# A change to a kernel

A Trainium2 kernel in Tile. Each change is traced through the code before it is run; then its result is given, and at the end why.

## The inputs

From the reference program:

~~~python
D_MODEL = 1024
BATCH = 1
SEQ = 512
DEPTH = 2
N_MIXERS = 4
HEAD_DIM = 64
N_HEADS_GROUP = D_MODEL // (N_MIXERS * HEAD_DIM)
GROUP_WIDTH = N_HEADS_GROUP * HEAD_DIM
MIX_WIDTH = N_MIXERS * GROUP_WIDTH
Q_BLK = 128
GRID_W = 64
NA_ROWS = 8
NA_COLS = 16
DIFF_QK_DIM = HEAD_DIM // 2
DIL_PATTERNS = ((128, 1), (512, 4), (2048, 16))
MLA_Q_RANK = D_MODEL // 4
MLA_KV_RANK = D_MODEL // 8
MLA_NOPE = HEAD_DIM
MLA_ROPE = HEAD_DIM // 2
MLA_V = HEAD_DIM
ROPE_THETA = 10000.0
T5_BUCKETS = 32
T5_MAX_DIST = 1024
T5_HEADS = 2 * N_HEADS_GROUP
D_FF = ((8 * D_MODEL + 3 * 256 - 1) // (3 * 256)) * 256
IN_WIDTH = 9 * GROUP_WIDTH + MLA_Q_RANK + MLA_KV_RANK + MLA_ROPE
EPS = 1e-6
kernel_name = 'hybrid_parallel_heads_encoder'
_drawn_inputs = setup_inputs
def setup_inputs(seed: int = 0) -> dict:
    key = jax.random.key(seed)
    ks = jax.random.split(key, 17)
    H = N_HEADS_GROUP
    def nrm(k, shape, scale):
        return jax.random.normal(k, shape, jnp.float32) * scale
    return {
        'x': nrm(ks[0], (BATCH, SEQ, D_MODEL), 1.0),
        'attn_norm': 1.0 + nrm(ks[1], (DEPTH, D_MODEL), 0.05),
        'w_in': nrm(ks[2], (DEPTH, D_MODEL, IN_WIDTH), D_MODEL ** -0.5),
        'na_rpb': nrm(ks[3], (DEPTH, H, 2 * NA_ROWS - 1, 2 * NA_COLS - 1), 0.1),
        'diff_lambda': nrm(ks[4], (DEPTH, 4, DIFF_QK_DIM), 0.1),
        'diff_subln': 1.0 + nrm(ks[5], (DEPTH, HEAD_DIM), 0.05),
        'mla_q_norm': 1.0 + nrm(ks[6], (DEPTH, MLA_Q_RANK), 0.05),
        'w_uq': nrm(ks[7], (DEPTH, MLA_Q_RANK, H * (MLA_NOPE + MLA_ROPE)), MLA_Q_RANK ** -0.5),
        'mla_kv_norm': 1.0 + nrm(ks[8], (DEPTH, MLA_KV_RANK), 0.05),
        'w_ukv': nrm(ks[9], (DEPTH, MLA_KV_RANK, H * (MLA_NOPE + MLA_V)), MLA_KV_RANK ** -0.5),
        't5_table': nrm(ks[10], (T5_BUCKETS, T5_HEADS), 0.1),
        'w_o': nrm(ks[11], (DEPTH, MIX_WIDTH, D_MODEL), MIX_WIDTH ** -0.5),
        'ffn_norm': 1.0 + nrm(ks[12], (DEPTH, D_MODEL), 0.05),
        'w_gate': nrm(ks[13], (DEPTH, D_MODEL, D_FF), D_MODEL ** -0.5),
        'w_up': nrm(ks[14], (DEPTH, D_MODEL, D_FF), D_MODEL ** -0.5),
        'w_down': nrm(ks[15], (DEPTH, D_FF, D_MODEL), D_FF ** -0.5),
        'final_norm': 1.0 + nrm(ks[16], (D_MODEL,), 0.05),
    }
def setup_inputs(seed=0):
    import zlib
    import numpy as np
    out = dict(_drawn_inputs(seed))
    spreads = {}
    factors = {'na_rpb': 5.962, 'mla_q_norm': 8.0, 'mla_kv_norm': 8.0}
    for name, (base, spread) in spreads.items():
        noise = np.random.default_rng([zlib.crc32(name.encode()), seed]).standard_normal(out[name].shape)
        drawn = base * np.exp(spread * noise) if base else spread * noise
        out[name] = __import__('jax').numpy.asarray(drawn.astype(out[name].dtype))
    for name, factor in factors.items():
        out[name] = (out[name] * factor).astype(out[name].dtype)
    return out
~~~

## The kernel

This version passes the check below.

~~~python
import math
from contextlib import ExitStack
import numpy as np
import concourse.bass as bass
import concourse.tile as tile
from concourse import mybir
from concourse.masks import make_identity
from concourse._compat import with_exitstack
F32 = mybir.dt.float32
F32R = mybir.dt.float32r
AF = mybir.ActivationFunctionType
ALU = mybir.AluOpType
AX = mybir.AxisListType
PSUM = bass.MemoryType.PSUM
P = 128
D = 1024
S = 512
NL = 2
KD = D // P
DFF = 2816
KF = DFF // P
EPS = 1e-6
BIG = 3.0e38
SLAB = 1024
SEL0, SEL1 = 576, 640
G_ATT, G_FFN, G_FIN, G_MQ, G_MKV, G_SUB = 0, 16, 32, 40, 44, 46
G_N = 48
IN_D, IN_C, IN_B, IN_A = 0, 3, 9, 15
N_IN = 21
@with_exitstack
def tile_encoder(ctx, tc, xT, gains, lamv, w_in, w_kr, w_uq, w_ukv, w_o, w_gu, w_dn,
                 t5, na_in, na_ed, onehot, crow, rope, sel, na_mask, na_emask, out):
    nc = tc.nc
    pool = lambda name, **k: ctx.enter_context(tc.tile_pool(name=name, bufs=1, **k))
    cst = pool("cst")
    wts = pool("wts")
    ps = pool("ps", space=PSUM)
    drm = pool("drm", space=bass.MemoryType.DRAM)
    def acc_bank(nm):
        return ps.tile([P, 512], F32, tag="acc", name=nm, bufs=3)
    def stat_bank(nm):
        return ps.tile([P, 512], F32, tag="tp", name=nm, bufs=2)
    x = []
    for k in range(KD):
        t = cst.tile([P, S], F32, name=f"x{k}")
        nc.sync.dma_start(t, xT[:, k, :])
        x.append(t)
    gn = cst.tile([P, G_N], F32, name="gn")
    nc.sync.dma_start(gn, gains)
    ident = cst.tile([P, P], F32, name="ident")
    make_identity(nc, ident)
    ones = cst.tile([P, P], F32, name="ones")
    nc.vector.memset(ones, 1.0)
    mhalf = cst.tile([P, 8], F32, name="mhalf")
    nc.vector.memset(mhalf, -0.5)
    hblk = cst.tile([P, 2], F32, name="hblk")
    nc.vector.memset(hblk, 0.0)
    nc.vector.memset(hblk[0:64, 0:1], 1.0)
    nc.vector.memset(hblk[64:128, 1:2], 1.0)
    def slab(src, n, lo_eng, nm):
        raw = wts.tile([P, SLAB], F32, tag="raw", name=f"raw_{nm}", bufs=3)
        nc.sync.dma_start(raw[:, :n], src)
        hi = wts.tile([P, SLAB], F32R, tag="whi", name=f"whi_{nm}", bufs=2)
        lo = wts.tile([P, SLAB], F32R, tag="wlo", name=f"wlo_{nm}", bufs=2)
        nc.scalar.copy(hi[:, :n], raw[:, :n])
        lo_eng.tensor_tensor(lo[:, :n], raw[:, :n], hi[:, :n].bitcast(F32), op=ALU.subtract)
        return hi, lo
    def split(hi, lo, src, hi_eng=None):
        nc.scalar.copy(hi, src)
        nc.vector.tensor_tensor(lo, src, hi.bitcast(F32), op=ALU.subtract)
    def dense(pt, w, xs, wcol, first=True, last=True, n=None):
        whi, wlo = w
        nk = len(xs)
        for k in range(nk):
            nc.tensor.matmul(pt, whi[:, k, wcol], xs[k][:, 0, :], start=first and k == 0, stop=False)
            nc.tensor.matmul(pt, whi[:, k, wcol], xs[k][:, 1, :], start=False, stop=False)
        for k in range(nk):
            nc.tensor.matmul(pt, wlo[:, k, wcol], xs[k][:, 0, :], start=False, stop=last and k == nk - 1)
    def norm_inputs(gcol, nm):
        hs = []
        acc = cst.tile([P, S], F32, tag="ssq", name=f"ssq_{nm}", bufs=1)
        for k in range(KD):
            h = cst.tile([P, 2, S], F32R, tag="h", name=f"h_{nm}{k}", bufs=8)
            g = gn[:, gcol + k : gcol + k + 1]
            nc.scalar.activation(h[:, 0, :], x[k], AF.Copy, scale=g)
            nc.vector.scalar_tensor_tensor(h[:, 1, :], x[k], g, h[:, 0, :].bitcast(F32),
                                           op0=ALU.mult, op1=ALU.subtract)
            hs.append(h)
        for k in range(KD):
            if k == 0:
                nc.scalar.activation(acc, x[k], AF.Square)
            else:
                sq = cst.tile([P, S], F32, tag="sq", name=f"sq_{nm}{k}", bufs=2)
                nc.scalar.activation(sq, x[k], AF.Square)
                nc.gpsimd.tensor_tensor(acc, acc, sq, op=ALU.add)
        return hs, acc
    def inv_rms(sums, n, nm):
        pt = stat_bank(f"ms_{nm}")
        for c in range(4):
            for i, t in enumerate(sums):
                nc.tensor.matmul(pt[:, c : c + 1], t[:, c * P : (c + 1) * P], ones[:, :1],
                                 start=i == 0, stop=i == len(sums) - 1)
        col = cst.tile([P, 4], F32, tag="col", name=f"col_{nm}", bufs=4)
        nc.vector.tensor_scalar(col, pt[:, :4], 1.0 / n, EPS, op0=ALU.mult, op1=ALU.add)
        r = cst.tile([P, 4], F32, tag="rcol", name=f"rcol_{nm}", bufs=4)
        nc.gpsimd.tensor_tensor(r, col, mhalf[:, :4], op=ALU.pow)
        dg = cst.tile([P, 4, P], F32, tag="sq", name=f"dg_{nm}", bufs=2)
        nc.vector.tensor_tensor(dg, ident.unsqueeze(1).to_broadcast([P, 4, P]),
                                r.unsqueeze(2).to_broadcast([P, 4, P]), op=ALU.mult)
        pb = stat_bank(f"bc_{nm}")
        nc.tensor.matmul(pb, ones, dg.rearrange("p a b -> p (a b)"), start=True, stop=True)
        bc = cst.tile([P, S], F32, tag="bc", name=f"bc_{nm}", bufs=3)
        nc.scalar.copy(bc, pb)
        return r, bc
    hs, ssq = norm_inputs(G_ATT, "a0")
    selr = []
    for i, n in enumerate((SEL0, SEL1)):
        t = wts.tile([P, SLAB], F32, tag="raw", name=f"raw_sel{i}", bufs=3)
        nc.sync.dma_start(t[:, :n], sel[:, i * SEL0 : i * SEL0 + n])
        d = cst.tile([P, n], F32R, name=f"sel{i}")
        nc.gpsimd.tensor_scalar(d, t[:, :n], 1.0, 1.0, op0=ALU.mult, op1=ALU.mult)
        selr.append(d)
    def spread(pt, s, order, src):
        step, off = ((128, 64), (160, 32))[order]
        w = selr[order]
        nc.tensor.matmul(pt, w[:, step * s + off : step * s + off + P], src[:, 0, :], start=True, stop=False)
        nc.tensor.matmul(pt, w[:, step * s : step * s + P], src[:, 1, :], start=False, stop=True)
    emask = cst.tile([P, 2], F32, name="emask")
    nc.sync.dma_start(emask, na_emask)
    nmask = cst.tile([P, 2, P], F32, name="nmask")
    nc.sync.dma_start(nmask, na_mask)
    tab = cst.tile([32, 8], F32, name="tab")
    nc.sync.dma_start(tab, t5)
    oh = wts.tile([32, SLAB], F32, tag="raw", name="oh", bufs=3)
    nc.sync.dma_start(oh, onehot)
    cr = wts.tile([8, SLAB], F32, tag="raw", name="cr", bufs=3)
    nc.sync.dma_start(cr, crow)
    tb = drm.tile([8, SLAB], F32, name="tb")
    for i in range(2):
        pt = acc_bank(f"t5_{i}")
        c = slice(i * 512, (i + 1) * 512)
        nc.tensor.matmul(pt[:8], tab, oh[:, c], start=True, stop=True)
        tbs = cst.tile([8, 512], F32, tag="sq", name=f"tbs{i}", bufs=2)
        nc.vector.scalar_tensor_tensor(tbs, pt[:8], -1.0, cr[:, c], op0=ALU.mult, op1=ALU.add)
        nc.sync.dma_start(tb[:, c], tbs)
    lv = cst.tile([P, NL, 4, 32], F32, name="lv")
    nc.sync.dma_start(lv, lamv.partition_broadcast(P))
    nlam = []
    for l in range(NL):
        init = 0.8 - 0.6 * math.exp(-0.3 * l)
        sm = cst.tile([P, 2], F32, name=f"lsum{l}")
        junk = cst.tile([P, 32], F32, name=f"ljunk{l}")
        for j in range(2):
            nc.vector.tensor_tensor(junk, lv[:, l, 2 * j, :], lv[:, l, 2 * j + 1, :], op=ALU.mult)
            nc.vector.tensor_reduce(sm[:, j : j + 1], junk, axis=AX.X, op=ALU.add)
        le = cst.tile([P, 2], F32, name=f"lexp{l}")
        nc.scalar.activation(le, sm, AF.Exp)
        nl = cst.tile([P, 1], F32, name=f"nlam{l}")
        nc.vector.tensor_tensor(nl, le[:, 1:2], le[:, 0:1], op=ALU.subtract)
        nc.vector.tensor_scalar(nl, nl, -init, None, op0=ALU.add)
        nlam.append(nl)
    def attention(l, hs, ssq, pl):
        r_col, r_bc = inv_rms([ssq], D, f"at{l}")
        wi = lambda i: w_in[l, i]
        k8 = lambda w, c: tuple(t.rearrange("p (k c) -> p k c", c=c) for t in w)
        ALL = slice(0, P)
        def st_tile(nm):
            return pl.tile([P, 2, S], F32R, tag="st", name=f"{nm}_{l}", bufs=9)
        def in_tile(i, nm):
            w = k8(slab(wi(i), SLAB, nc.gpsimd, f"{nm}{l}"), P)
            pt = acc_bank(f"ip_{nm}{l}")
            dense(pt, w, hs, ALL)
            return pt
        def tmp(nm):
            return pl.tile([P, S], F32, tag="qf", name=f"{nm}_{l}", bufs=4)
        def pair_q(qf, nm):
            q = st_tile(f"qs_{nm}")
            nc.scalar.copy(q[0:64, 0, :], qf[0:64])
            nc.scalar.copy(q[64:128, 1, :], qf[64:128])
            nc.vector.tensor_tensor(q[64:128, 0, :], qf[0:64], q[0:64, 0, :].bitcast(F32), op=ALU.subtract)
            nc.vector.tensor_tensor(q[0:64, 1, :], qf[64:128], q[64:128, 1, :].bitcast(F32), op=ALU.subtract)
            return q
        def pair_k(kf, nm):
            ks = []
            for h in range(2):
                k = st_tile(f"ks_{nm}{h}")
                a, b = slice(64 * h, 64 * h + 64), slice(64 - 64 * h, 128 - 64 * h)
                nc.scalar.copy(k[a, 0, :], kf[a])
                nc.scalar.copy(k[b, 0, :], kf[a])
                nc.vector.tensor_tensor(k[a, 1, :], kf[a], k[a, 0, :].bitcast(F32), op=ALU.subtract)
                nc.gpsimd.tensor_tensor(k[b, 1, :], kf[a], k[a, 0, :].bitcast(F32), op=ALU.subtract)
                ks.append(k)
            return ks
        def scaled(pt, sc, bc, nm):
            t = tmp(nm)
            nc.vector.scalar_tensor_tensor(t, pt, sc, bc, op0=ALU.mult, op1=ALU.mult)
            return t
        def v_tokens(lhs, rhs, nk, col, nm):
            vh = pl.tile([P, 4, 256], F32R, tag="v", name=f"vh_{nm}{l}", bufs=4)
            vl = pl.tile([P, 4, 256], F32R, tag="v", name=f"vl_{nm}{l}", bufs=4)
            for c2 in range(2):
                pt = acc_bank(f"v_{nm}{l}{c2}")
                for cc in range(2):
                    c = 2 * c2 + cc
                    o = pt[:, cc * 256 : (cc + 1) * 256]
                    t = slice(c * P, (c + 1) * P)
                    for k in range(nk):
                        whi, wlo = rhs(k)
                        nc.tensor.matmul(o, lhs[k][:, 0, t], whi, start=k == 0, stop=False)
                        nc.tensor.matmul(o, lhs[k][:, 0, t], wlo, start=False, stop=False)
                        nc.tensor.matmul(o, lhs[k][:, 1, t], whi, start=False, stop=k == nk - 1)
                    nc.scalar.activation(vh[:, c, :], o, AF.Copy, scale=col[:, c : c + 1])
                    nc.vector.scalar_tensor_tensor(vl[:, c, :], o, col[:, c : c + 1], vh[:, c, :].bitcast(F32),
                                                   op0=ALU.mult, op1=ALU.subtract)
            return vh, vl
        def in_values(i, nm):
            wa = k8(slab(wi(i), SLAB, nc.gpsimd, f"v{nm}a{l}"), 256)
            wb = k8(slab(wi(i + 1), SLAB, nc.gpsimd, f"v{nm}b{l}"), 256)
            rhs = lambda k: tuple(t[:, k % 4, :] for t in (wa if k < 4 else wb))
            return v_tokens(hs, rhs, KD, r_col, nm)
        mix = {}
        def mix_tile(m, p):
            mix[m, p] = pl.tile([P, 2, S], F32R, tag="mix", name=f"mix{m}{p}_{l}", bufs=4)
            return mix[m, p]
        def soft(sc, bias, n, nm):
            mx = pl.tile([P, 1], F32, tag="mx", name=f"mx_{nm}", bufs=6)
            e = pl.tile([P, S], F32, tag="E", name=f"e_{nm}", bufs=4)
            den = pl.tile([P, 1], F32, tag="den", name=f"den_{nm}", bufs=6)
            if bias is None:
                nc.vector.tensor_reduce(mx, sc, axis=AX.X, op=ALU.min)
                src = sc
            else:
                src = e[:, :n]
                nc.vector.tensor_tensor_reduce(out=src, in0=sc, in1=bias, scale=1.0, scalar=BIG,
                                               op0=ALU.add, op1=ALU.min, accum_out=mx)
            nc.scalar.activation(e[:, :n], src, AF.Exp, bias=mx, scale=-1.0, accum_out=den)
            rd = pl.tile([P, 1], F32, tag="rd", name=f"rd_{nm}", bufs=6)
            nc.vector.reciprocal(rd, den)
            return e, rd
        def score_bank(nm):
            return ps.tile([P, 512], F32, tag="sc", name=f"sc_{nm}", bufs=2)
        def transposed(e, dst, lo, pos):
            tp = ps.tile([P, 512], F32, tag="tp", name="tp", bufs=2)
            for j in range(4):
                nc.tensor.transpose(tp[:, j * P : (j + 1) * P], e[:, j * P : (j + 1) * P], ident)
            tv = tp.rearrange("p (j q) -> p j q", j=4)
            nc.scalar.copy(dst[:, :, pos], tv)
            nc.vector.tensor_tensor(lo[:, :, pos], tv, dst[:, :, pos].bitcast(F32), op=ALU.subtract)
        def attend(unit, v, m, p, fin):
            vh, vl = v
            for hh in range(2):
                nm = f"{m}{p}{hh}{l}"
                pv = ps.tile([P, 512], F32, tag="pv", name=f"pv_{nm}", bufs=1)
                for qp in range(2):
                    th = pl.tile([P, 4, 256], F32R, tag="PT", name=f"th_{nm}{qp}", bufs=4)
                    tl = pl.tile([P, 4, 256], F32R, tag="PT", name=f"tl_{nm}{qp}", bufs=4)
                    for qq in range(2):
                        e = unit(hh, 2 * qp + qq, f"{nm}{qp}{qq}")
                        transposed(e, th, tl, slice(qq * P, (qq + 1) * P))
                    o = pv[:, qp * 256 : (qp + 1) * 256]
                    vs = slice(p * P, (p + 1) * P)
                    for j in range(4):
                        nc.tensor.matmul(o, vh[:, j, vs], th[:, j, :], start=j == 0, stop=False)
                        nc.tensor.matmul(o, vh[:, j, vs], tl[:, j, :], start=False, stop=False)
                        nc.tensor.matmul(o, vl[:, j, vs], th[:, j, :], start=False, stop=j == 3)
                fin(hh, pv)
        def plain_fin(m, p):
            mt = mix_tile(m, p)
            def fin(hh, pv):
                r = slice(64 * hh, 64 * hh + 64)
                split(mt[r, 0, :], mt[r, 1, :], pv[r])
            return fin
        def d_inputs():
            sums, cqs = [], []
            for i in range(2):
                pt = in_tile(IN_D + i, f"cq{i}")
                cqf = pl.tile([P, S], F32, tag="qf", name=f"cq{i}_{l}", bufs=4)
                nc.vector.tensor_tensor(cqf, pt, r_bc, op=ALU.mult)
                sq = cst.tile([P, S], F32, tag="sq", name=f"cqs{i}_{l}", bufs=2)
                nc.scalar.activation(sq, cqf, AF.Square)
                sums.append(sq)
                cqs.append(cqf)
            pt = in_tile(IN_D + 2, "ckv")
            ckf = pl.tile([P, S], F32, tag="qf", name=f"ckv_{l}", bufs=4)
            nc.vector.tensor_tensor(ckf, pt, r_bc, op=ALU.mult)
            sq = cst.tile([P, S], F32, tag="sq", name=f"cks_{l}", bufs=2)
            nc.scalar.activation(sq, ckf, AF.Square)
            _, fq = inv_rms(sums, 256, f"q{l}")
            ropeT = pl.tile([P, 2, S], F32, tag="st", name=f"rope_{l}", bufs=9)
            nc.sync.dma_start(ropeT, rope)
            w = k8(slab(w_kr[l], 512, nc.gpsimd, f"kr{l}"), 64)
            pt = acc_bank(f"kr{l}")
            dense(pt[:64], w, hs, slice(0, 64))
            ka = tmp("kra")
            kb = tmp("krb")
            nc.vector.tensor_tensor(ka[:32], pt[0:32], ropeT[0:32, 0, :], op=ALU.mult)
            nc.vector.tensor_tensor(kb[:32], pt[32:64], ropeT[32:64, 1, :], op=ALU.mult)
            nc.vector.tensor_tensor(ka[:32], ka[:32], kb[:32], op=ALU.add)
            nc.vector.tensor_tensor(ka[:32], ka[:32], r_bc[:32], op=ALU.mult)
            kr = pl.tile([P, S], F32R, tag="kr", name=f"krs_{l}", bufs=1)
            nc.scalar.copy(kr[0:32], ka[0:32])
            nc.scalar.copy(kr[64:96], ka[0:32])
            nc.vector.tensor_tensor(kr[32:64], ka[0:32], kr[0:32].bitcast(F32), op=ALU.subtract)
            nc.vector.tensor_tensor(kr[96:128], ka[0:32], kr[0:32].bitcast(F32), op=ALU.subtract)
            fkc, fk = inv_rms([sq], 128, f"kv{l}")
            def normed(srcs, g0, nm):
                o = []
                for i, s in enumerate(srcs):
                    t = pl.tile([P, 2, S], F32R, tag="st", name=f"cn_{nm}{i}_{l}", bufs=9)
                    g = gn[:, g0 + i : g0 + i + 1]
                    nc.scalar.activation(t[:, 0, :], s, AF.Copy, scale=g)
                    nc.vector.scalar_tensor_tensor(t[:, 1, :], s, g, t[:, 0, :].bitcast(F32),
                                                   op0=ALU.mult, op1=ALU.subtract)
                    o.append(t)
                return o
            cn = normed(cqs, G_MQ + 2 * l, "q")
            kn = normed([ckf], G_MKV + l, "k")
            return cn, kn, fq, fk, fkc, kr, ropeT
        def d_project(dn):
            cn, kn, fq, fk, fkc, kr, ropeT = dn
            sc = -(96.0 ** -0.5)
            wq = k8(slab(w_uq[l], SLAB, nc.gpsimd, f"uq{l}"), 512)
            qs, kss = [], []
            wk = k8(slab(w_ukv[l], 512, nc.gpsimd, f"ukv{l}"), 512)
            for p in range(2):
                pt = acc_bank(f"uq{p}{l}")
                dense(pt, wq, cn, slice(p * P, (p + 1) * P))
                qs.append(pair_q(scaled(pt, sc, fq, f"qn{p}"), f"d{p}"))
                pt = acc_bank(f"uk{p}{l}")
                dense(pt, wk, kn, slice(p * P, (p + 1) * P))
                kss.append(pair_k(scaled(pt, 1.0, fk, f"kn{p}"), f"d{p}"))
            v = v_tokens(kn, lambda k: tuple(t[:, 0, 256:512] for t in wk), 1, fkc, "d")
            ra = pl.tile([P, S], F32, tag="qf", name=f"ra_{l}", bufs=4)
            rb = pl.tile([P, S], F32, tag="qf", name=f"rb_{l}", bufs=4)
            for i, t in enumerate((ra, rb)):
                pt = acc_bank(f"ur{i}{l}")
                dense(pt, wq, cn, slice((2 + i) * P, (3 + i) * P))
                nc.vector.scalar_tensor_tensor(t, pt, sc, ropeT[:, i, :], op0=ALU.mult, op1=ALU.mult)
            nc.vector.tensor_tensor(ra, ra, rb, op=ALU.add)
            nc.vector.tensor_tensor(ra, ra, fq, op=ALU.mult)
            rn = pl.tile([P, 2, S], F32R, tag="st", name=f"rn_{l}", bufs=9)
            split(rn[:, 0, :], rn[:, 1, :], ra)
            qr = []
            for hp in range(2):
                t = pl.tile([P, 2, S], F32R, tag="st", name=f"qr{hp}_{l}", bufs=9)
                for hh in range(2):
                    h = 2 * hp + hh
                    pt = acc_bank(f"qr{h}{l}")
                    spread(pt, h, 0, rn)
                    nc.scalar.copy(t[:, hh, :], pt)
                qr.append(t)
            return qs, kss, qr, kr, v
        def d_attend(p, prj):
            qs, kss, qr, kr, v = prj
            def unit(hh, qb, nm):
                sc = score_bank(nm)
                t = slice(qb * P, (qb + 1) * P)
                nc.tensor.matmul(sc, qs[p][:, hh, t], kss[p][hh][:, 0, :], start=True, stop=False)
                nc.tensor.matmul(sc, qs[p][:, hh, t], kss[p][hh][:, 1, :], start=False, stop=False)
                nc.tensor.matmul(sc, qr[p][:, hh, t], kr, start=False, stop=True)
                e, rd = soft(sc, None, S, nm)
                nc.gpsimd.tensor_scalar(e, e, rd, 1.0, op0=ALU.mult, op1=ALU.mult)
                return e
            attend(unit, v, 3, p, plain_fin(3, p))
        def t5_tile(h):
            t = pl.tile([P, 896], F32, tag="aux", name=f"t5_{h}_{l}", bufs=2)
            a = tb[h : h + 1, :]
            nc.sync.dma_start(t, bass.AP(tensor=a.tensor, offset=a.offset, ap=[[1, P], [1, 896]]))
            return t
        def c_project(p):
            i = IN_C + 2 + 2 * p
            q = pair_q(scaled(in_tile(i, f"qc{p}"), -0.125, r_bc, f"qc{p}"), f"c{p}")
            k = pair_k(scaled(in_tile(i + 1, f"kc{p}"), 1.0, r_bc, f"kc{p}"), f"c{p}")
            return q, k
        def c_attend(p, prj, v):
            q, k = prj
            tt = {}
            def unit(hh, qb, nm):
                if hh not in tt:
                    tt[hh] = t5_tile(4 + 2 * p + hh)
                sc = score_bank(nm)
                t = slice(qb * P, (qb + 1) * P)
                nc.tensor.matmul(sc, q[:, hh, t], k[hh][:, 0, :], start=True, stop=False)
                nc.tensor.matmul(sc, q[:, hh, t], k[hh][:, 1, :], start=False, stop=True)
                e, rd = soft(sc, tt[hh][:, 511 + P * qb : P * qb - 1 if qb else None : -1], S, nm)
                nc.gpsimd.tensor_scalar(e, e, rd, 1.0, op0=ALU.mult, op1=ALU.mult)
                return e
            attend(unit, v, 2, p, plain_fin(2, p))
        def b_project(p):
            i = IN_B + 2 + 2 * p
            nat = []
            for j, (sc, nm) in enumerate(((-(32.0 ** -0.5), "qb"), (1.0, "kb"))):
                f = scaled(in_tile(i + j, f"{nm}{p}"), sc, r_bc, f"{nm}{p}")
                t = pl.tile([P, 2, S], F32R, tag="st", name=f"{nm}n{p}_{l}", bufs=9)
                split(t[:, 0, :], t[:, 1, :], f)
                nat.append(t)
            st = []
            for s in range(4):
                t = st_tile(f"sb{p}{s}")
                for j in range(2):
                    pt = acc_bank(f"sb{p}{s}{j}{l}")
                    spread(pt, s, j, nat[j])
                    if j == 0:
                        nc.scalar.copy(t[:, j, :], pt)
                    else:
                        nc.vector.tensor_copy(t[:, j, :], pt)
                st.append(t)
            return st
        def b_attend(p, st, v):
            tt = {}
            of = pl.tile([P, S], F32, tag="qf", name=f"ob{p}_{l}", bufs=4)
            def unit(hh, qb, nm):
                if hh not in tt:
                    tt[hh] = t5_tile(2 * p + hh)
                t = slice(qb * P, (qb + 1) * P)
                es = []
                for c in range(2):
                    sc = score_bank(f"{nm}{c}")
                    s = st[2 * hh + c]
                    nc.tensor.matmul(sc, s[:, 0, t], s[:, 1, :], start=True, stop=True)
                    es.append(soft(sc, tt[hh][:, 511 + P * qb : P * qb - 1 if qb else None : -1], S, f"{nm}{c}"))
                (e0, r0), (e1, r1) = es
                nc.gpsimd.tensor_scalar(e1, e1, r1, nlam[l], op0=ALU.mult, op1=ALU.mult)
                nc.vector.scalar_tensor_tensor(e0, e0, r0, e1, op0=ALU.mult, op1=ALU.add)
                return e0
            def fin(hh, pv):
                r = slice(64 * hh, 64 * hh + 64)
                nc.scalar.copy(of[r], pv[r])
            attend(unit, v, 1, p, fin)
            sq = cst.tile([P, S], F32, tag="sq", name=f"obs{p}_{l}", bufs=2)
            nc.scalar.activation(sq, of, AF.Square)
            pt = stat_bank(f"obm{p}{l}")
            for c in range(4):
                nc.tensor.matmul(pt[:, 2 * c : 2 * c + 2], sq[:, c * P : (c + 1) * P], hblk, start=True, stop=True)
            col = pl.tile([P, 8], F32, tag="bcol", name=f"obc{p}_{l}", bufs=2)
            nc.vector.tensor_scalar(col, pt[:, :8], 1.0 / 64, EPS, op0=ALU.mult, op1=ALU.add)
            rc = pl.tile([P, 8], F32, tag="bcol", name=f"obr{p}_{l}", bufs=2)
            nc.gpsimd.tensor_tensor(rc, col, mhalf, op=ALU.pow)
            rs = cst.tile([P, 8, 64], F32, tag="sq", name=f"obw{p}_{l}", bufs=2)
            nc.vector.tensor_copy(rs, rc.unsqueeze(2).to_broadcast([P, 8, 64]))
            pb = stat_bank(f"obb{p}{l}")
            for c in range(4):
                nc.tensor.matmul(pb[:, c * P : (c + 1) * P],
                                 rs[:, 2 * c : 2 * c + 2, :].rearrange("p a b -> p (a b)"), ident,
                                 start=True, stop=True)
            nc.vector.scalar_tensor_tensor(of, of, subg[:, l : l + 1], pb, op0=ALU.mult, op1=ALU.mult)
            mt = mix_tile(1, p)
            split(mt[:, 0, :], mt[:, 1, :], of)
        def blk3(ap):
            return ap.rearrange("p (r c) -> p r c", r=8)[:, :, 8:56].rearrange("p r (b i) -> p b r i", b=3)
        def edge(ap):
            return ap.rearrange("p (r g c) -> p r g c", r=8, g=8)[:, :, 0:8:7, :]
        def q3(ap):
            return ap[:, 0:384].rearrange("p (b r i) -> p b r i", b=3, r=8)
        def qe(ap):
            return ap[:, 384:512].rearrange("p (r s c) -> p r s c", r=8, s=2)
        def a_bias():
            raw = wts.tile([P, 4, 144], F32, tag="raw", name=f"nar_{l}", bufs=3)
            a = na_in[l]
            for h in range(4):
                nc.sync.dma_start(raw[:, h, :], bass.AP(tensor=a.tensor, offset=a.offset + 272 * h,
                                                        ap=[[1, P], [1, 144]]))
            bi = pl.tile([P, 4, 2, P], F32, tag="st", name=f"nabi_{l}", bufs=9)
            for s in range(2):
                nc.vector.tensor_tensor(bi[:, :, s, :], nmask[:, s, :].unsqueeze(1).to_broadcast([P, 4, P]),
                                        raw[:, :, 143 - 16 * s : 15 - 16 * s if s == 0 else None : -1], op=ALU.subtract)
            rw = wts.tile([P, 4, 8, 24], F32, tag="raw", name=f"naw_{l}", bufs=3)
            a = na_ed[l]
            for r in range(8):
                nc.sync.dma_start(
                    rw[16 * r : 16 * r + 16].rearrange("p h a b -> p h (a b)"),
                    bass.AP(tensor=a.tensor, offset=a.offset + 24 * (7 - r), ap=[[4 * 368, 16], [368, 4], [1, 192]]))
            be = pl.tile([P, 4, 2, P], F32, tag="st", name=f"nabe_{l}", bufs=9)
            for s in range(2):
                nc.gpsimd.tensor_scalar(be[:, :, s, :].rearrange("p h (a b) -> p h a b", a=8), rw[:, :, :, 0:16],
                                        -1.0, emask[:, s : s + 1], op0=ALU.mult, op1=ALU.add)
            return bi, be
        def a_project(p):
            i = IN_A + 2 + 2 * p
            pt = in_tile(i, f"qa{p}")
            f = tmp(f"qa{p}")
            nc.vector.tensor_tensor(q3(f), blk3(pt), blk3(r_bc), op=ALU.mult)
            nc.vector.tensor_tensor(qe(f), edge(pt), edge(r_bc), op=ALU.mult)
            q = pair_q(f, f"a{p}")
            k = pair_k(scaled(in_tile(i + 1, f"ka{p}"), -0.125, r_bc, f"ka{p}"), f"a{p}")
            return q, k
        def a_values():
            vh = pl.tile([P, 4, 256], F32R, tag="v", name=f"vh_a{l}", bufs=4)
            vl = pl.tile([P, 4, 256], F32R, tag="v", name=f"vl_a{l}", bufs=4)
            for p in range(2):
                pt = in_tile(IN_A + p, f"va{p}")
                f = tmp(f"va{p}")
                cols = lambda t: t.rearrange("p (r j i) -> p j r i", r=8, j=4)
                nc.vector.tensor_tensor(f.rearrange("p (j r i) -> p j r i", j=4, r=8), cols(pt), cols(r_bc),
                                        op=ALU.mult)
                tp = acc_bank(f"vat{p}{l}")
                for j in range(4):
                    nc.tensor.transpose(tp[:, j * P : (j + 1) * P], f[:, j * P : (j + 1) * P], ident)
                c = slice(p * P, (p + 1) * P)
                split(vh[:, :, c], vl[:, :, c], tp.rearrange("p (j d) -> p j d", j=4))
            return vh, vl
        def a_attend(p, prj, v, bias):
            q, k = prj
            vh, vl = v
            bi, be = bias
            mt = mix_tile(0, p)
            place = [(0, 0), (3, 0), (0, 1), (1, 0), (1, 1), (2, 0), (2, 1), (3, 1)]
            for hh in range(2):
                nm = f"0{p}{hh}{l}"
                kk = k[hh].rearrange("p t (r j i) -> p t j r i", r=8, j=4)
                ee = []
                for b2 in range(2):
                    sc = score_bank(f"{nm}{b2}")
                    e2 = pl.tile([P, S], F32, tag="E", name=f"e_{nm}{b2}", bufs=4)
                    for bb in range(2):
                        b = 2 * b2 + bb
                        c = slice(bb * 256, (bb + 1) * 256)
                        jj = slice(b, b + 2) if b < 3 else slice(0, 4, 3)
                        lhs = q[:, hh, b * P : (b + 1) * P]
                        nc.tensor.matmul(sc[:, c], lhs, kk[:, 0, jj], start=True, stop=False)
                        nc.tensor.matmul(sc[:, c], lhs, kk[:, 1, jj], start=False, stop=True)
                        mx = pl.tile([P, 1], F32, tag="mx", name=f"mx_{nm}{b}", bufs=6)
                        den = pl.tile([P, 1], F32, tag="den", name=f"den_{nm}{b}", bufs=6)
                        rd = pl.tile([P, 1], F32, tag="rd", name=f"rd_{nm}{b}", bufs=6)
                        bt = (bi if b < 3 else be)[:, 2 * p + hh].rearrange("p s k -> p (s k)")
                        nc.vector.tensor_tensor_reduce(out=e2[:, c], in0=sc[:, c], in1=bt, scale=1.0, scalar=BIG,
                                                       op0=ALU.add, op1=ALU.min, accum_out=mx)
                        nc.scalar.activation(e2[:, c], e2[:, c], AF.Exp, bias=mx, scale=-1.0, accum_out=den)
                        nc.vector.reciprocal(rd, den)
                        nc.gpsimd.tensor_scalar(e2[:, c], e2[:, c], rd, 1.0, op0=ALU.mult, op1=ALU.mult)
                    ee.append(e2)
                th = pl.tile([P, 8, P], F32R, tag="PT", name=f"th_{nm}", bufs=4)
                tl = pl.tile([P, 8, P], F32R, tag="PT", name=f"tl_{nm}", bufs=4)
                for g in range(2):
                    tp = ps.tile([P, 512], F32, tag="tp", name=f"tp_{nm}{g}", bufs=2)
                    for u in range(4):
                        b, s = place[4 * g + u]
                        c0 = (b % 2) * 256 + s * P
                        nc.tensor.transpose(tp[:, u * P : (u + 1) * P], ee[b // 2][:, c0 : c0 + P], ident)
                    split(th[:, 4 * g : 4 * g + 4, :].rearrange("p a b -> p (a b)"),
                          tl[:, 4 * g : 4 * g + 4, :].rearrange("p a b -> p (a b)"), tp)
                pv = ps.tile([P, 512], F32, tag="pv", name=f"pv_{nm}", bufs=1)
                pvb = pv.rearrange("p (b q) -> p b q", b=4)
                vs = slice(p * P, (p + 1) * P)
                outs = {0: slice(0, 4, 3), 1: slice(0, 2), 2: slice(1, 3), 3: slice(2, 4)}
                for n, j in enumerate((0, 2, 1, 3)):
                    o = pvb[:, outs[j], :]
                    ms = ((vh, th), (vh, tl), (vl, th))
                    for i, (vv, pp) in enumerate(ms):
                        nc.tensor.matmul(o, vv[:, j, vs], pp[:, 2 * j : 2 * j + 2, :],
                                         start=n == 0 and i == 0, stop=n == 3 and i == 2,
                                         skip_group_check=True)
                r = slice(64 * hh, 64 * hh + 64)
                for f, g in ((blk3, q3), (edge, qe)):
                    split(f(mt[r, 0, :]), f(mt[r, 1, :]), g(pv[r]))
        def out_part(part, kts, last):
            for mp in range(4):
                w = slab(w_o[l, part, mp], SLAB, nc.gpsimd, f"wo{part}{mp}{l}")
                w = tuple(t.rearrange("p (m k c) -> p m k c", m=2, k=4) for t in w)
                for mm in range(2):
                    m = 2 * mp + mm
                    pt = acc_bank(f"wo{part}{m}{l}")
                    dense(pt, (w[0][:, mm], w[1][:, mm]), kts, ALL)
                    nc.vector.tensor_tensor(x[m], x[m], pt, op=ALU.add)
        dn = d_inputs()
        vc = in_values(IN_C, "c")
        pd = d_project(dn)
        pc0 = c_project(0)
        d_attend(0, pd)
        pc1 = c_project(1)
        d_attend(1, pd)
        vb = in_values(IN_B, "b")
        pb0 = b_project(0)
        c_attend(0, pc0, vc)
        ab = a_bias()
        pb1 = b_project(1)
        c_attend(1, pc1, vc)
        va = a_values()
        pa0 = a_project(0)
        b_attend(0, pb0, vb)
        out_part(0, [mix[3, 0], mix[3, 1], mix[2, 0], mix[2, 1]], False)
        pa1 = a_project(1)
        b_attend(1, pb1, vb)
        a_attend(0, pa0, va, ab)
        a_attend(1, pa1, va, ab)
        out_part(1, [mix[1, 0], mix[1, 1], mix[0, 0], mix[0, 1]], True)
    def ffn(l, hs, ssq, pl):
        _, r_bc = inv_rms([ssq], D, f"ff{l}")
        act = []
        for m in range(KF):
            pts = []
            for j in range(2):
                w = slab(w_gu[l, m, j], SLAB, nc.vector, f"gu{m}{j}{l}")
                w = tuple(t.rearrange("p (k c) -> p k c", c=P) for t in w)
                pt = acc_bank(f"gu{m}{j}{l}")
                dense(pt, w, hs, slice(0, P))
                pts.append(pt)
            t = lambda n: pl.tile([P, S], F32, tag=n, name=f"{n}{m}_{l}", bufs=2)
            g, u, th = t("g"), t("u"), t("th")
            nc.vector.tensor_tensor(g, pts[0], r_bc, op=ALU.mult)
            nc.scalar.activation(th, g, AF.Tanh, scale=0.5)
            nc.vector.scalar_tensor_tensor(u, pts[1], 0.5, r_bc, op0=ALU.mult, op1=ALU.mult)
            nc.vector.scalar_tensor_tensor(th, th, 1.0, g, op0=ALU.add, op1=ALU.mult)
            nc.gpsimd.tensor_tensor(u, u, th, op=ALU.mult)
            a = pl.tile([P, 2, S], F32R, tag="act", name=f"act{m}_{l}", bufs=KF)
            split(a[:, 0, :], a[:, 1, :], u)
            act.append(a)
        for m in range(KD):
            pt = acc_bank(f"dn{m}{l}")
            for i, k0 in enumerate(range(0, KF, 8)):
                n = min(8, KF - k0)
                w = slab(w_dn[l, m][:, k0 * P : (k0 + n) * P], n * P, nc.vector, f"dn{m}{i}{l}")
                w = tuple(t.rearrange("p (k c) -> p k c", c=P) for t in w)
                dense(pt, w, act[k0 : k0 + n], slice(0, P), first=k0 == 0, last=k0 + n == KF)
            nc.vector.tensor_tensor(x[m], x[m], pt, op=ALU.add)
    subg = cst.tile([P, NL], F32, name="subg")
    for l in range(NL):
        nc.vector.tensor_scalar(subg[:, l : l + 1], gn[:, G_SUB + l : G_SUB + l + 1],
                                1.0 - (0.8 - 0.6 * math.exp(-0.3 * l)), None, op0=ALU.mult)
    for l in range(NL):
        if l:
            hs, ssq = norm_inputs(G_ATT + KD * l, f"a{l}")
        with tc.tile_pool(name=f"att{l}", bufs=1) as pl:
            attention(l, hs, ssq, pl)
        hs, ssq = norm_inputs(G_FFN + KD * l, f"f{l}")
        with tc.tile_pool(name=f"ffn{l}", bufs=1) as pl:
            ffn(l, hs, ssq, pl)
    acc = cst.tile([P, S], F32, tag="ssq", name="ssq_fin", bufs=1)
    for k in range(KD):
        if k == 0:
            nc.scalar.activation(acc, x[k], AF.Square)
        else:
            sq = cst.tile([P, S], F32, tag="sq", name=f"sq_fin{k}", bufs=2)
            nc.scalar.activation(sq, x[k], AF.Square)
            nc.vector.tensor_tensor(acc, acc, sq, op=ALU.add)
    _, bc = inv_rms([acc], D, "fin")
    for k in range(KD):
        nc.vector.scalar_tensor_tensor(x[k], x[k], gn[:, G_FIN + k : G_FIN + k + 1], bc, op0=ALU.mult, op1=ALU.mult)
        nc.sync.dma_start(out[:, k, :], x[k])
def _bucket(rel):
    n = np.abs(rel)
    large = 8 + (np.log(np.maximum(n, 1) / 8.0) / math.log(128.0) * 8 + 1e-9).astype(np.int64)
    return np.where(rel > 0, 16, 0) + np.where(n < 8, n, np.minimum(large, 15))
def _tiles(w, c):
    k, m = w.shape
    return w.reshape(k // P, P, m // c, c).transpose(2, 1, 0, 3).reshape(m // c, P, (k // P) * c)
def _layout(i):
    a = {n: np.asarray(v) for n, v in i.items()}
    f = np.float32
    o = {}
    o["xT"] = a["x"][0].T.reshape(KD, P, S).transpose(1, 0, 2)
    cols = lambda v: v.reshape(-1, P).T
    o["gains"] = np.concatenate(
        [cols(a["attn_norm"]), cols(a["ffn_norm"]), cols(a["final_norm"]), cols(a["mla_q_norm"]),
         cols(a["mla_kv_norm"]), np.concatenate([a["diff_subln"].T] * 2, 0)], 1)
    o["lamv"] = a["diff_lambda"].reshape(NL, 4, 32)
    wi, kr = [], []
    half = np.concatenate([np.arange(16, 32), np.arange(16)])
    for l in range(NL):
        w = a["w_in"][l]
        g = lambda j, n=256: w[:, 256 * j : 256 * j + n]
        sl = [_tiles(g(9), P), _tiles(w[:, 2560:2688], P)]
        for q, k, v in ((6, 7, 8), (3, 4, 5)):
            vv = g(v)
            sl.append(np.stack([_tiles(vv[s : s + 512], 256)[0] for s in (0, 512)]))
            tq, tk = _tiles(g(q), P), _tiles(g(k), P)
            sl.append(np.stack([tq[0], tk[0], tq[1], tk[1]]))
        sl.append(_tiles(g(2), P))
        tq, tk = _tiles(g(0), P), _tiles(g(1), P)
        sl.append(np.stack([tq[0], tk[0], tq[1], tk[1]]))
        wi.append(np.concatenate(sl, 0))
        r = w[:, 2688:2720]
        kr.append(_tiles(np.concatenate([r, r[:, half]], 1), 64)[0])
    o["w_in"] = np.stack(wi)
    o["w_kr"] = np.stack(kr)
    uq, ukv, wo, gu, dn = [], [], [], [], []
    for l in range(NL):
        w = a["w_uq"][l].reshape(256, 4, 96)
        w = np.concatenate([w[:, :, :64].reshape(256, 256), w[:, :, 64:].reshape(256, 128),
                            w[:, :, 64:][:, :, half].reshape(256, 128)], 1)
        uq.append(_tiles(w, 512)[0])
        w = a["w_ukv"][l].reshape(128, 4, 128)
        ukv.append(np.concatenate([w[:, :, :64].reshape(128, 256), w[:, :, 64:].reshape(128, 256)], 1))
        w = a["w_o"][l].reshape(8, P, 4, 2, P)
        wo.append(np.stack([w[[6, 7, 4, 5]], w[[2, 3, 0, 1]]]).transpose(0, 3, 2, 4, 1, 5).reshape(2, 4, P, SLAB))
        gu.append(np.stack([_tiles(a["w_gate"][l], P), _tiles(a["w_up"][l], P)], 1))
        dn.append(_tiles(a["w_down"][l], P))
    o["w_uq"], o["w_ukv"], o["w_o"] = np.stack(uq), np.stack(ukv), np.stack(wo)
    o["w_gu"], o["w_dn"] = np.stack(gu), np.stack(dn)
    o["t5"] = a["t5_table"]
    rp = a["na_rpb"]
    o["na_in"] = np.concatenate([np.zeros((NL, 4, 16), f), rp[..., 7:23].reshape(NL, 4, 240),
                                 np.zeros((NL, 4, 16), f)], 2)[..., ::-1]
    z = np.zeros((NL, 4, 15, 1), f)
    sides = [np.concatenate([rp[..., 8:31], z], 3).reshape(NL, 4, 360),
             np.concatenate([rp[..., 0:23], z], 3).reshape(NL, 4, 360)]
    ed = []
    for t in sides:
        for c in range(8):
            n = 7 - c
            ed.append(np.concatenate([t[..., n:], np.zeros((NL, 4, n + 8), f)], 2))
    o["na_ed"] = np.stack(ed, 1)
    d = 511 - np.arange(SLAB)
    oh = np.zeros((32, SLAB), f)
    oh[_bucket(d), np.arange(SLAB)] = 1.0
    o["onehot"] = oh
    n = np.abs(d)
    cnt = (n <= 64).astype(int) + ((d % 4 == 0) & (n <= 256)) + ((d % 16 == 0) & (n <= 1024))
    row = np.where(cnt == 0, BIG, -np.log(np.maximum(cnt, 1))).astype(f)
    o["crow"] = np.concatenate([np.zeros((4, SLAB), f), np.tile(row, (4, 1))], 0)
    inv = np.power(f(10000.0), -np.arange(16, dtype=f) / f(16))
    ang = np.arange(S, dtype=f)[:, None] * inv[None, :]
    cos, sin = np.cos(ang).T.astype(f), np.sin(ang).T.astype(f)
    o["rope"] = np.stack([np.tile(np.concatenate([cos, cos], 0), (4, 1)),
                          np.tile(np.concatenate([-sin, sin], 0), (4, 1))], 1)
    s = np.zeros((P, SEL0 + SEL1), f)
    m = np.arange(32)
    for q in range(4):
        for c in (128 * q + 64, 128 * q + 96, SEL0 + 160 * q + 32, SEL0 + 160 * q + 96):
            s[32 * q + m, c + m] = 1.0
    o["sel"] = s
    i1 = np.arange(P) % 16
    mk = np.zeros((P, 2, P), f)
    mk[:, 0] = np.where(i1[None, :] >= i1[:, None], 0, BIG)
    mk[:, 1] = np.where(i1[None, :] < i1[:, None], 0, BIG)
    o["na_mask"] = mk
    side = (np.arange(P) // 8) % 2
    o["na_emask"] = np.stack([np.where(side == 0, 0, BIG), np.where(side == 1, 0, BIG)], 1).astype(f)
    return {n: np.ascontiguousarray(v) for n, v in o.items()}
_INS = ["xT", "gains", "lamv", "w_in", "w_kr", "w_uq", "w_ukv", "w_o", "w_gu", "w_dn", "t5", "na_in", "na_ed",
        "onehot", "crow", "rope", "sel", "na_mask", "na_emask"]
def kernel(**inputs):
    import concourse.bacc as _bacc
    from concourse.bass_utils import run_bass_kernel_spmd as _run
    nc = _bacc.Bacc("TRN2", target_bir_lowering=False, num_devices=1)
    data = _layout(inputs)
    arrays, args = {}, []
    for name in _INS:
        a = data[name]
        arrays[f"in_{name}_dram"] = a
        args.append(nc.dram_tensor(f"in_{name}_dram", a.shape, mybir.dt.from_np(a.dtype), kind="ExternalInput").ap())
    args.append(nc.dram_tensor("out_0_dram", (P, KD, S), F32, kind="ExternalOutput").ap())
    with tile.TileContext(nc) as tc:
        tile_encoder(tc, *args)
    r = _run(nc, [arrays], core_ids=[0])
    got = r.results[0]["out_0_dram"]
    return np.ascontiguousarray(got.transpose(1, 0, 2).reshape(D, S).T)[None]
~~~

## The check

Each version is built for the chip and then run in the instruction-level simulator with its race detector on. The run must end, and the outputs must be finite and agree with the reference within bounds. A version can fail by a data race, a semaphore race, a deadlock, NaN or inf, wrong values, a read of memory that it has not written, or a refusal by the build. The simulator fills memory that was never written with NaN and refuses most reads of bytes that still belong to an earlier tile. Tile gives a tile its slot at its first write; tiles of one tag take their slots in the order in which the code first writes them, while other ready work may be reordered; a deadlock over slots is found when the kernel is built. The race detector takes semaphore waits and drains, with what follows from them, as order. Queue order serves between TensorE's matmuls and transposes, except in the row-tile case below; on another engine it does not order a compute instruction's write after an earlier compute instruction's read, whatever the distance. It also counts as data races, when nothing orders them, two engines on one PSUM bank and 32-partition quadrant, reads included; two matmuls from different row tiles of one tiling mode into one bank and quadrant; and two Pool instructions in which different Q7 cores both read or both write the same 16 partitions, the cores being counted from each operand's start partition. A wait on an engine's compute instruction covers its earlier compute instructions. Most reads of SBUF or PSUM bytes last written under another tensor's name are refused, padding included.

## Change 1, to the kernel above

~~~diff
--- before.py
+++ after.py
@@ -563,27 +563,27 @@
                     dense(pt, (w[0][:, mm], w[1][:, mm]), kts, ALL)
                     nc.vector.tensor_tensor(x[m], x[m], pt, op=ALU.add)
         dn = d_inputs()
+        vb = in_values(IN_B, "b")
+        pb0 = b_project(0)
+        pd = d_project(dn)
+        b_attend(0, pb0, vb)
+        pb1 = b_project(1)
+        b_attend(1, pb1, vb)
         vc = in_values(IN_C, "c")
-        pd = d_project(dn)
         pc0 = c_project(0)
         d_attend(0, pd)
         pc1 = c_project(1)
         d_attend(1, pd)
-        vb = in_values(IN_B, "b")
-        pb0 = b_project(0)
+        va = a_values()
+        pa0 = a_project(0)
         c_attend(0, pc0, vc)
         ab = a_bias()
-        pb1 = b_project(1)
+        pa1 = a_project(1)
         c_attend(1, pc1, vc)
-        va = a_values()
-        pa0 = a_project(0)
-        b_attend(0, pb0, vb)
-        out_part(0, [mix[3, 0], mix[3, 1], mix[2, 0], mix[2, 1]], False)
-        pa1 = a_project(1)
-        b_attend(1, pb1, vb)
+        out_part(0, [mix[1, 0], mix[1, 1], mix[3, 0], mix[3, 1]], False)
         a_attend(0, pa0, va, ab)
         a_attend(1, pa1, va, ab)
-        out_part(1, [mix[1, 0], mix[1, 1], mix[0, 0], mix[0, 1]], True)
+        out_part(1, [mix[2, 0], mix[2, 1], mix[0, 0], mix[0, 1]], True)
     def ffn(l, hs, ssq, pl):
         _, r_bc = inv_rms([ssq], D, f"ff{l}")
         act = []
@@ -682,7 +682,7 @@
         w = a["w_ukv"][l].reshape(128, 4, 128)
         ukv.append(np.concatenate([w[:, :, :64].reshape(128, 256), w[:, :, 64:].reshape(128, 256)], 1))
         w = a["w_o"][l].reshape(8, P, 4, 2, P)
-        wo.append(np.stack([w[[6, 7, 4, 5]], w[[2, 3, 0, 1]]]).transpose(0, 3, 2, 4, 1, 5).reshape(2, 4, P, SLAB))
+        wo.append(np.stack([w[[2, 3, 6, 7]], w[[4, 5, 0, 1]]]).transpose(0, 3, 2, 4, 1, 5).reshape(2, 4, P, SLAB))
         gu.append(np.stack([_tiles(a["w_gate"][l], P), _tiles(a["w_up"][l], P)], 1))
         dn.append(_tiles(a["w_down"][l], P))
     o["w_uq"], o["w_ukv"], o["w_o"] = np.stack(uq), np.stack(ukv), np.stack(wo)
~~~

### Trace

1. The diff, hunk by hunk.
 - Hunk 1 reorders the calls in `attention`. B's values, `b_project(0)`, `b_attend(0)`, `b_project(1)` and `b_attend(1)` now surround `d_project`. C's values, `c_project` and `d_attend` follow, and A's values and projections move in between. Tags touched include "st" (9), "v" (4), "qf" (4), "mix" (4), "whi"/"wlo" (2), and PSUM "acc", "sc", "tp", "pv".
 - Also in hunk 1, `out_part(0)` takes mixers 1 and 3, and `out_part(1)` takes 2 and 0.
 - Hunk 2 changes the `w_o` row blocks to `[2,3,6,7]` and `[4,5,0,1]`.

2. Does the host layout match? Mixer m, pair p has row block 2m+p. `mix[1,0], mix[1,1], mix[3,0], mix[3,1]` is 2,3,6,7, and `mix[2,*], mix[0,*]` is 4,5,0,1. Both parts agree with the new index lists, and the shapes are unchanged.

3. "v": vb takes 2 slots and vd takes 2. vc's first write then needs vb freed, and vb's last reader is `b_attend(1)`, earlier in the code. va needs vd freed by `d_attend(1)`, also earlier. This ring holds if those attends run.

4. "st" through `b_project(0)`. `d_inputs` leaves `ropeT`, cn0, cn1 and kn, which is 4 live tiles. The two `nat` tiles make 6, and sb0 to sb2 make 9. Does sb3 find a slot? Its first write is `nc.scalar.copy(t[:, j, :], pt)` after `spread(pt, s, 0, nat[0])` with s=3, the last read of nat[0]. That slot is free by then, so sb3 fits. After the j=1 spread nat[1] goes too, leaving 8 live: rope, cn0, cn1, kn, sb0..3.

5. "st" in `d_project`. q0 makes 9, and ks00 would be the tenth. Can later work free a slot? `b_attend(0)` units for hh=0 write only "aux", "sc", "E", "mx", "den", "rd", "tp", "PT" and "pv", none of which `d_project` writes. They may be scheduled ahead, releasing sb0 and sb1. `v_tokens` releases kn. That gives three slots, for ks00, ks01 and q1.

6. Is "qf" a block there, given that `of` is first written after rb? With q0, ks00, ks01 and q1 written, the temporaries qn0, kn0 and qn1 are free. ra and rb can then be written, and the ur matmuls and rope multiplies release cn0, cn1 and `ropeT`. `of` follows, then hh=1 finishes and sb2 and sb3 go. So `d_project` and `b_attend(0)` can both complete.

7. What remains live after them? `return qs, kss, qr, kr, v` keeps qs (2), kss (2×2=4) and qr (2): 8 "st" tiles. `kr` has its own tag, and rn dies at its last spread. All eight are read only in `d_attend`: `qs[p]`, `kss[p][hh]`, `qr[p]`.

8. `b_project(1)` next. The first nat tile (qbn1) takes the ninth slot. The second (kbn1) is first written by `split(t[:, 0, :], t[:, 1, :], f)` and needs a tenth. Can qbn1 be freed first? Its readers are `spread(pt, s, 0, nat[0])` for s=0..3. Their results go to sb10..sb13, "st" tiles first written after kbn1. In any case, s=0 copies into sb10, which needs its own slot, and even full release of qbn1 could not house kbn1 together with four sb tiles beside 8 live ones.

9. Can `d_attend(0)` run ahead to free q0, ks00, ks01 and qr0, as in step 5? Its first unit calls `score_bank(nm)`, tag "sc", and `soft` writes "mx", "E", "den" and "rd". `b_attend(1)` comes earlier in the code and writes the same tags. Tiles of one tag are first written in code order, so `d_attend(0)`'s first "sc" tile must follow all sixteen of `b_attend(1)`'s. Those matmuls read `st[2 * hh + c]`, the sb tiles that have no slot.
 The cycle is: kbn1 waits for a D tile's release, the release waits for `d_attend(0)`, that waits for `b_attend(1)`'s "sc" tiles, and those wait for kbn1.

10. Could D's tiles be delayed instead? They precede `b_project(1)`'s in the same tag, so they are written first. In the earlier order each project is followed by the attend of an older set, so the oldest set always drains. Here D's set is older than B1 but attended after it.

11. Remaining places. `mix[2,0]` is a fifth "mix" tile before `out_part(0)` in the code. `out_part(0)` reads only mixers 1 and 3, so it might run ahead; this comes after the stall either way. The new call order adds no new kind of operand, and each read name keeps its writer.

12. Weighing: the slot cycle of steps 8 and 9 does not depend on timing and exists in layer 0. It should be met when the kernel is built, before any numeric comparison. The forecast is a deadlock over the "st" slots.

Verdict before the run: it deadlocks (chance of passing: 4 in 100).

### Result

The version deadlocked.

~~~text
DeadlockException: Deadlock detected!
Tile t5_4_0_2369 (needed by I-2370, InstDMACopy from kernel.py::368) is waiting for a slot of tag 'aux' of pool 'att0' (bufs=2); all of that tag's slots are held by t5_2_0_1190, t5_3_0_1330.
Tile whi_qc00_1611 (needed by I-1613, InstTensorCopy from kernel.py::65) is waiting for a slot of tag 'whi' of pool 'wts' (bufs=2); all of that tag's slots are held by whi_vca0_1491, whi_vcb0_1497.
Tile kbn1_0_1147 (needed by I-1148, InstTensorCopy from kernel.py::69) is waiting for a slot of tag 'st' of pool 'att0' (bufs=9); all of that tag's slots are held by ks_d00_0_670, ks_d01_0_675, ks_d10_0_700, ks_d11_0_705, qbn1_0_1111, qr0_0_757, qr1_0_766, qs_d0_0_659, qs_d1_0_689.
Tile raw_kc10_1943 (needed by I-1944, InstDMACopy from kernel.py::62) is waiting for a slot of tag 'raw' of pool 'wts' (bufs=3); all of that tag's slots are held by raw_kc00_1647, raw_qc00_1609, raw_qc10_1905.
If the tiles on a line above must be live at the same time, raise bufs= for their tag or give some of them another tag.
  line 743, in kernel: with tile.TileContext(nc) as tc:
~~~

## Trying a fix

Steps 7 to 9 found it: the nine "st" holders are D's eight tiles plus qbn1_0_1111, and kbn1_0_1147 waits. D's projection must follow B's last attend. Step 11's fifth "mix" tile also leans on run-ahead, so out_part(0) moves before c_attend(0).

~~~diff
--- before.py
+++ after.py
@@ -566,8 +566,8 @@
         vb = in_values(IN_B, "b")
         pb0 = b_project(0)
-        pd = d_project(dn)
         b_attend(0, pb0, vb)
         pb1 = b_project(1)
         b_attend(1, pb1, vb)
+        pd = d_project(dn)
         vc = in_values(IN_C, "c")
         pc0 = c_project(0)
@@ -577,9 +577,9 @@
         va = a_values()
         pa0 = a_project(0)
+        out_part(0, [mix[1, 0], mix[1, 1], mix[3, 0], mix[3, 1]], False)
         c_attend(0, pc0, vc)
         ab = a_bias()
         pa1 = a_project(1)
         c_attend(1, pc1, vc)
-        out_part(0, [mix[1, 0], mix[1, 1], mix[3, 0], mix[3, 1]], False)
         a_attend(0, pa0, va, ab)
         a_attend(1, pa1, va, ab)
~~~

Each B projection now starts beside four D inputs, peaks at nine "st" tiles and drains to four. D's projection then releases kn for ks11 and leaves eight. C's and A1's projections still need the following attend to run ahead, but those attends write none of the projections' tags. Four "mix" tiles are read before the fifth. The remaining risk is an uncounted ring or a race from new slot neighbours, and it looks small. Chance of passing: 89 in 100.

The patched version passed the check.

The pass confirms that the new call order clears the slot cycle; the patched version was not run on a chip. It cures the fault for the check and keeps B first, but gives up overlapping `d_project` with `b_attend(0)`. "must follow B's last attend" is too strong: a place between `pb1` and `b_attend(1)` repeats the counts of steps 4 to 6, untested. The `out_part(0)` move was not tested alone, so its need is unproven.

## Why change 1 failed

The deciding rule, from the stated check, is that tiles of one tag are first written in code order: a later attend cannot run ahead to free `st` slots past an earlier attend that shares its `sc` tag. Before the change, the D set was attended before any attend that needed the B projections' tiles, so its slots could always drain.

On a chip. The build stops while the instructions are being ordered, so no program exists and nothing reaches a chip.

The trace in hindsight. Steps 7 to 9 decided it. The message also shows `qr0` and `qr1` written, so `d_project` got through its `st` tiles, as step 6 concluded.

Step 10 is false in "each project is followed by the attend of an older set": in the earlier order `d_project` is followed directly by `pc0 = c_project(0)`, with no attend between them.

Step 11's doubt over a fifth "mix" tile before `out_part(0)` is not settled for the changed order, because the patched version moves that call ahead of `c_attend(0)`. The kernel before the change has the same pattern for one tile, with `mix[1,0]` written in `b_attend(0)` before `out_part(0)`, and it passes; the changed order has a sixth tile as well, `mix[2,1]`.

To carry over. When project and attend calls that share slot tags are reordered, count the tiles still live at each later project, then check whether the attend that would free them must first write another shared tag after an attend that needs the missing tiles.
